# A change to a kernel

A Trainium2 kernel in Tile for eight cores. Each change is traced through the code before it is run; then its result is given, and at the end why.

## The inputs

From the reference program:

~~~python
D_MODEL = 2048
BATCH = 1
SEQ = 256
DEPTH = 2
N_A_LAYERS = DEPTH // 2
N_B_LAYERS = DEPTH - N_A_LAYERS
N_META = 16
D_FF = 4 * D_MODEL
GDN_HEAD_DIM = 128
GDN_QK_HEADS = D_MODEL // 128
GDN_V_HEADS = 2 * GDN_QK_HEADS
GDN_QK_DIM = GDN_QK_HEADS * GDN_HEAD_DIM
GDN_V_DIM = GDN_V_HEADS * GDN_HEAD_DIM
GDN_CONV_DIM = 2 * GDN_QK_DIM + GDN_V_DIM
GDN_IN_DIM = GDN_CONV_DIM + GDN_V_DIM + 2 * GDN_V_HEADS
GDN_CONV_K = 4
CHUNK = 64
DIFF_HEADS = D_MODEL // 256
DIFF_QK_DIM = 128
DIFF_V_DIM = 2 * DIFF_QK_DIM
DIFF_Q_DIM = DIFF_HEADS * 2 * DIFF_QK_DIM
DIFF_KV_DIM = DIFF_Q_DIM + DIFF_HEADS * DIFF_V_DIM
ROT_DIM = DIFF_QK_DIM // 4
ROPE_THETA = 500000.0
Q_BLOCK = 128
EPS = 1e-6
kernel_name = 'yoco_gdn_diffattn_hybrid'
_drawn_inputs = setup_float32
def setup_float32(seed: int = 0) -> dict:
    key = jax.random.key(0)
    ks = jax.random.split(key, 17)
    f32 = jnp.float32
    def dense(k, shape, fan_in):
        return jax.random.normal(k, shape, f32) * fan_in ** -0.5
    def gain(k, shape):
        return 1.0 + 0.05 * jax.random.normal(k, shape, f32)
    x = jax.random.normal(ks[0], (BATCH, SEQ, D_MODEL), f32)
    meta_tokens = jax.random.normal(ks[1], (N_META, D_MODEL), f32)
    norm_gains = gain(ks[2], (DEPTH, 4, D_MODEL))
    mlp_w_up = dense(ks[3], (DEPTH, D_MODEL, D_FF), D_MODEL)
    mlp_w_down = dense(ks[4], (DEPTH, D_FF, D_MODEL), D_FF)
    gdn_w_in = dense(ks[5], (N_A_LAYERS, D_MODEL, GDN_IN_DIM), D_MODEL)
    gdn_conv_w = dense(ks[6], (N_A_LAYERS, GDN_CONV_K, GDN_CONV_DIM), GDN_CONV_K)
    gdn_a_log = jnp.log(jax.random.uniform(ks[7], (N_A_LAYERS, GDN_V_HEADS), f32, 1.0, 16.0))
    dt = jnp.exp(jax.random.uniform(ks[8], (N_A_LAYERS, GDN_V_HEADS), f32,
                                    math.log(1e-3), math.log(1e-1)))
    gdn_dt_bias = dt + jnp.log(-jnp.expm1(-dt))
    gdn_o_norm = gain(ks[9], (N_A_LAYERS, GDN_HEAD_DIM))
    gdn_w_out = dense(ks[10], (N_A_LAYERS, GDN_V_DIM, D_MODEL), GDN_V_DIM)
    kv_norm = gain(ks[11], (D_MODEL,))
    w_kv = dense(ks[12], (D_MODEL, DIFF_KV_DIM), D_MODEL)
    diff_w_q = dense(ks[13], (N_B_LAYERS, D_MODEL, DIFF_Q_DIM), D_MODEL)
    diff_lambda = 0.1 * jax.random.normal(ks[14], (N_B_LAYERS, 4, DIFF_QK_DIM), f32)
    diff_subln = gain(ks[15], (N_B_LAYERS, DIFF_V_DIM))
    diff_w_o = dense(ks[16], (N_B_LAYERS, DIFF_HEADS * DIFF_V_DIM, D_MODEL), DIFF_HEADS * DIFF_V_DIM)
    return {'x': x, 'meta_tokens': meta_tokens, 'norm_gains': norm_gains,
            'mlp_w_up': mlp_w_up, 'mlp_w_down': mlp_w_down,
            'gdn_w_in': gdn_w_in, 'gdn_conv_w': gdn_conv_w, 'gdn_a_log': gdn_a_log,
            'gdn_dt_bias': gdn_dt_bias, 'gdn_o_norm': gdn_o_norm, 'gdn_w_out': gdn_w_out,
            'kv_norm': kv_norm, 'w_kv': w_kv, 'diff_w_q': diff_w_q, 'diff_lambda': diff_lambda,
            'diff_subln': diff_subln, 'diff_w_o': diff_w_o}
def setup_float32(seed=0):
    import zlib
    import numpy as np
    out = dict(_drawn_inputs(seed))
    spreads = {}
    factors = {'diff_lambda': 14.21}
    for name, (base, spread) in spreads.items():
        noise = np.random.default_rng([zlib.crc32(name.encode()), seed]).standard_normal(out[name].shape)
        drawn = base * np.exp(spread * noise) if base else spread * noise
        out[name] = __import__('jax').numpy.asarray(drawn.astype(out[name].dtype))
    for name, factor in factors.items():
        out[name] = (out[name] * factor).astype(out[name].dtype)
    return out
def setup_inputs():
    return {k: jnp.asarray(v).astype(jnp.bfloat16) for k, v in setup_float32(0).items()}
~~~

## The kernel

This version passes the check below. Parts that the changes do not touch are left out, as marked.

~~~python
import math
import ml_dtypes
import numpy as np
import concourse.bass as bass
from concourse import mybir
BF = mybir.dt.bfloat16
F32 = mybir.dt.float32
ALU = mybir.AluOpType
ACTF = mybir.ActivationFunctionType
AX = mybir.AxisListType
ALL8 = ("core_a", "core_b", "hbm")
GROUPS = [list(range(8))]
D = 2048
KT = 16
EPS = 1e-6
NEG = -1e30
LAMBDA_INIT = 0.8 - 0.6 * math.exp(-0.3)
NMETA = 16
LTOT = 272
RING = 37
def input_shard_spec():
    return {
        "mlp_w_up": (None, None, ALL8),
        "mlp_w_down": (None, ALL8, None),
        "gdn_w_out": (None, ALL8, None),
        "gdn_a_log": (None, ALL8),
        "gdn_dt_bias": (None, ALL8),
        "diff_w_q": (None, None, ALL8),
        "diff_w_o": (None, ALL8, None),
    }
def _slot_positions(s):
    if s == 0:
        return np.array([p for r in range(8) for p in [2 * r, 2 * r + 1] + [16 + 16 * r + j for j in range(16)]])
    return np.arange(144, 272)
# ... lines 35 to 63 left out
    names.append([k for k in t if k not in names[0] + names[1]])
# ... lines 65 to 73 left out
    rope = []
# ... lines 75 to 78 left out
    rope = np.concatenate(rope, 1).astype(np.float32)
    return big, off, rope
def kernel(tc, ins, outs):
    nc = tc.nc
    out = outs[0]
    V, A, G, T, SY = nc.vector, nc.scalar, nc.gpsimd, nc.tensor, nc.sync
    big, off, rope_np = _tables()
    big_d = [nc.inline_tensor(b, name="ctab%d" % i) for i, b in enumerate(big)]
    rope_d = nc.inline_tensor(rope_np, name="rtab")
    pid = nc.sync.partition_id()
    import contextlib
    es = contextlib.ExitStack()
    with es:
        P = es.enter_context(tc.sbuf_pool(name="per", bufs=1))
        W = es.enter_context(tc.sbuf_pool(name="wring", bufs=RING))
        S2 = es.enter_context(tc.sbuf_pool(name="scr", bufs=2))
        PM = es.enter_context(tc.psum_pool(name="pmm", bufs=3))
        PG = es.enter_context(tc.psum_pool(name="pg", bufs=5))
        PN = PG
        def st(shape, dt, name):
            return P.tile(shape, dt, name=name)
        SHARE = {
# ... lines 101 to 103 left out
            "xxt": "c3", "nsq": "c3",
            "gr": "c4",
            "osq": "c7", "sg0": "c7", "vT": "c7", "ar": "c7",
            "otg": "c8", "sg1": "c8", "asq": "c8",
            "orr": "c9", "l2sq": "c9", "l2r": "c9", "aw": "c9",
        }
        def sc(shape, dt, tag):
            if tag not in SHARE:
                return S2.tile(shape, dt, name=tag, tag=tag)
            w = 576 if dt == BF else 288
            t = S2.tile([128, w], dt, name=tag, tag=SHARE[tag])
            n = int(np.prod(shape[1:]))
            v = t[0 : shape[0], 0:n]
            return v if len(shape) == 2 else v.rearrange("p (a b) -> p a b", a=shape[1])
        def bank(pool, shape, dt=F32):
            tag = pool.name if hasattr(pool, "name") and isinstance(pool.name, str) else "b"
            t = pool.tile([128, 512] if dt == F32 else [128, 1024], dt, name="bank_%s" % ("f" if dt == F32 else "h"), tag="bank")
            return t
        def pview(pool, p, dims, dt=F32):
            t = bank(pool, None, dt)
            n = int(np.prod(dims))
            v = t[0:p, 0:n]
            if len(dims) == 2:
                return v.rearrange("p (a b) -> p a b", a=dims[0])
            if len(dims) == 3:
                return v.rearrange("p (a b c) -> p a b c", a=dims[0], b=dims[1])
            return v
        def bc(ap, axis, n):
            shape = list(ap.shape)
            shape.insert(axis, n)
            return ap.unsqueeze(axis).to_broadcast(shape)
        rr = [0]
        def evac(o, i):
            rr[0] += 1
            if rr[0] % 2:
                A.copy(o, i)
            else:
                V.tensor_copy(o, i)
# ... lines 142 to 145 left out
        def rsqrt(o, i, e=0, scale=1.0):
            p = o.shape[0]
            shape = list(o.shape)
            n = int(np.prod(shape[1:]))
            t = S2.tile([128, 512], F32, name="lnt", tag="lnt")[0:p, 0:n]
            if len(shape) == 3:
                t = t.rearrange("p (a b) -> p a b", a=shape[1])
            A.activation(t, i, ACTF.Ln, bias=epsc[0:p, e : e + 1], scale=scale)
            A.activation(o, t, ACTF.Exp, scale=-0.5)
        xin = ins["x"]
        meta = ins["meta_tokens"]
        CH = [(0, 16), (16, 128), (144, 128)]
        def wraw():
            return W.tile([128, 1024], BF, name="wu", tag="wu")
        ct = [st([128, b.shape[1]], BF, "ct%d" % i) for i, b in enumerate(big)]
        x_t = []
        for src in (xin[0, 0:128, :], meta[:, :], xin[0, 128:256, :]):
            n = src.shape[0]
            hs_ = [wraw(), wraw()]
            for i in range(2):
                SY.dma_start(out=hs_[i][0:n, :], in_=src[:, i * 1024 : i * 1024 + 1024])
            if not x_t:
                SY.dma_start(out=ct[0][:], in_=big_d[0][:, :])
            x_t.append(hs_)
        x_t = [x_t[1], x_t[0], x_t[2]]
        def C(name, p=128, n=None):
            i, o, w = off[name]
            return ct[i][0:p, o : o + (w if n is None else n)]
        rows1 = st([128, 128], BF, "rows1")
        rows2 = st([1, 128], BF, "rows2")
        rows3 = st([32, 128], BF, "rows3")
        cw = ins["gdn_conv_w"]
        G.dma_start(out=rows1[:], in_=ins["norm_gains"].rearrange("l g (k f) -> (l g k) f", f=128))
        G.dma_start(out=rows2[0:1, :], in_=ins["gdn_o_norm"][:, :])
        albc = st([128, 4], BF, "albc")
        dtbc = st([128, 4], BF, "dtbc")
        G.dma_start(out=albc[:], in_=ins["gdn_a_log"][0, :].partition_broadcast(128))
        G.dma_start(out=dtbc[:], in_=ins["gdn_dt_bias"][0, :].partition_broadcast(128))
        rope = st([32, 544], F32, "rope")
        lamt = st([128, 512], BF, "lamt")
        win = ins["gdn_w_in"]
        wba = st([128, KT, 8], BF, "wba")
        def wunit(src):
            t = W.tile([128, 1024], BF, name="wu", tag="wu")
            a = src.shape[1]
            SY.dma_start(out=t[:].rearrange("p (a b) -> p a b", a=a), in_=src)
            return t
        def wcols256(w2d, c0):
            units = []
            for u in range(4):
                src = w2d[u * 512 : (u + 1) * 512, c0].rearrange("(k p) c -> p k c", p=128)
                units.append(wunit(src))
            return lambda k, j: units[k // 4][:, (k % 4) * 256 + j * 128 : (k % 4) * 256 + j * 128 + 128]
        def transpose_rows(rows, n, name):
            ps = pview(PN, 128, [n], BF)
            T.transpose(ps, rows[0:n, :], C("ident", n, n))
            o = st([128, n], F32, name)
            V.tensor_copy(o[:], ps)
            return o
        qk_w = [wcols256(win[0], bass.ds(pid * 256 + 0, 256))]
        cvr = wraw()[0:4, :]
        r0 = 0
        for base, per in ((0, 256), (2048, 256), (4096, 512)):
            SY.dma_start(out=cvr[:, r0 : r0 + per], in_=cw[0, :, bass.ds(pid * per + base, per)])
            r0 += per
        SY.dma_start(out=ct[1][:], in_=big_d[1][:, :])
        for j, base in ((0, 12288), (4, 12320)):
            SY.dma_start(
                out=wba[:, :, j : j + 4],
                in_=win[0, :, bass.ds(pid * 4 + base, 4)].rearrange("(k p) c -> p k c", p=128),
            )
        qk_w.append(wcols256(win[0], bass.ds(pid * 256 + 2048, 256)))
        gt = transpose_rows(rows1, 128, "gt")
        g2 = transpose_rows(rows2, 1, "g2")
        def gain(l, g):
            o = (l * 4 + g) * 16
            return gt[:, o : o + 16]
        onh = g2[:, 0:1]
        def conv_tap(tile, tap):
            return cvh[:, tile, tap : tap + 1]
        dg = {}
        def make_diag(i):
            dg[i] = S2.tile([128, 2, 4, 128], BF, name="dg", tag=("mact0", "mact1", "recv0_0", "recv0_1")[i], bufs=1)
            for j in range(2):
                for tap in range(4):
                    V.tensor_scalar(dg[i][:, j, tap, :], C("ident"), conv_tap(2 * i + j, tap), None, ALU.mult)
        def silu(o, i, n):
            e = sc([128, 2, 144], F32, "sg0")[:, :, 0:n]
            A.activation(e, i, ACTF.Exp, scale=-1.0)
            V.tensor_scalar(e, e, 1e15, None, ALU.min)
            A.activation(e, e, ACTF.Ln, bias=1.0)
            sg = sc([128, 2, 144], BF, "sg1")[:, :, 0:n]
            A.activation(sg, e, ACTF.Exp, scale=-1.0)
            V.tensor_tensor(o, i, sg, ALU.mult)
        hnS = [
            S2.tile([128, KT, 144], BF, name="hnA", tag="hx0", bufs=1),
            S2.tile([128, KT, 128], BF, name="hnB", tag="hx1", bufs=1),
        ]
        for ci in (1, 0, 2):
            c0, n = CH[ci]
            hn0, h0 = (hnS[1], 0) if ci == 2 else (hnS[0], c0)
            xt = x_t[ci]
            ss = sc([128, 2], F32, "ss")
            xs = [wraw(), wraw()]
            A.activation(xs[0][0:n, :], xt[0][0:n, :], ACTF.Square, accum_out=ss[0:n, 0:1])
            V.scalar_tensor_tensor(xs[1][0:n, :], xt[1][0:n, :], 1.0, xt[1][0:n, :], ALU.mult, ALU.mult, accum_out=ss[0:n, 1:2])
            rs = sc([128, 1], F32, "rs")
            V.tensor_tensor(rs[0:n], ss[0:n, 0:1], ss[0:n, 1:2], ALU.add)
            rsqrt(rs[0:n], rs[0:n], scale=1.0 / D)
            for i in range(2):
                V.tensor_scalar(xs[i][0:n, :], xt[i][0:n, :], rs[0:n], None, ALU.mult)
            for q in range(4):
                ps = pview(PG, 128, [4, n], BF)
                for k in range(4):
                    kk = q * 4 + k
                    T.transpose(ps[:, k, :], xs[kk // 8][0:n, (kk % 8) * 128 : (kk % 8) * 128 + 128], C("ident", n, n))
                if q % 2 == 0 or n < 128:
                    V.tensor_tensor(hn0[:, q * 4 : q * 4 + 4, h0 : h0 + n], ps, bc(gain(0, 0)[:, q * 4 : q * 4 + 4], 2, n), ALU.mult)
                else:
                    for k in range(4):
# ... lines 266 to 268 left out
        for t in range(8):
            T.transpose(cvp[:, t, :], cvr[:, t * 128 : t * 128 + 128], C("ident", 4, 4))
        cvh = st([128, 8, 4], F32, "cvh")
        V.tensor_copy(cvh[:], cvp)
        ba = pview(PN, 128, [3, 8])
        for ci, c0 in enumerate((0, 16, 144)):
# ... lines 275 to 277 left out
        A.activation(th[:], ba[:, :, 0:4], ACTF.Exp, scale=-1.0)
        V.tensor_scalar(th[:], th[:], 1e30, 1.0, ALU.min, ALU.add)
        V.reciprocal(th[:], th[:])
        nbeta = st([128, 3, 4], F32, "nbeta")
        V.tensor_scalar(nbeta[:], th[:], -1.0, None, ALU.mult)
        aa = st([128, 3, 4], F32, "aa")
        V.tensor_tensor(aa[:], ba[:, :, 4:8], bc(dtbc[:], 1, 3), ALU.add)
        ab = st([128, 3, 4], F32, "ab")
        V.scalar_tensor_tensor(ab[:], aa[:], -1.0, aa[:], ALU.mult, ALU.min)
# ... lines 287 to 290 left out
        V.tensor_scalar(aa[:], aa[:], 0.0, None, ALU.max)
        V.tensor_tensor(aa[:], aa[:], ab[:], ALU.add)
        V.tensor_tensor(aa[:], aa[:], bc(ea[:], 1, 3), ALU.mult)
        ghl = st([128, 2, 3, 4], BF, "ghl")
        V.tensor_scalar(ghl[:, 0], aa[:], -1.0, None, ALU.mult)
        V.scalar_tensor_tensor(ghl[:, 1], aa[:], -1.0, ghl[:, 0], ALU.mult, ALU.subtract)
        STR = [(0, 144, 18, [0, 1]), (144, 128, 16, [2])]
        pc = st([128, 8, 3 + LTOT], BF, "pc")
# ... lines 299 to 301 left out
        gz = [st([128, 4, 144], BF, "gzA"), st([128, 4, 128], BF, "gzB")]
        def proj(s, w, ti):
            s0, n = STR[s][0], STR[s][1]
            ps = pview(PM, 128, [2, n])
            for j in range(2):
                for k in range(KT):
                    T.matmul(ps[:, j, :], w(k, j), hnS[s][:, k, :], start=(k == 0), stop=(k == KT - 1))
            return ps
        def conv(s, w, ti):
            s0, n = STR[s][0], STR[s][1]
            ps = proj(s, w, ti)
            A.copy(pc[:, ti : ti + 2, 3 + s0 : 3 + s0 + n], ps)
            cp = pview(PG, 128, [2, n])
            for j in range(2):
                for tap in range(4):
                    T.matmul(cp[:, j, :], dg[ti // 2][:, j, tap, :], pc[:, ti + j, s0 + tap : s0 + tap + n], start=(tap == 0), stop=(tap == 3))
            silu(sl[s][:, ti : ti + 2, :], cp, n)
        def l2(s, ti):
            n = STR[s][1]
            isq = ti == 0
            src = sl[s][:, ti : ti + 2, :]
            sq = sc([128, 2, 144], BF, "l2sq")
            A.activation(sq[:, :, 0:n], src, ACTF.Square)
            ps = pview(PG, 128, [2, n])
            T.matmul(ps, C("o128" if isq else "one"), sq[:, :, 0:n], start=True, stop=True)
            r = sc([128, 2, 144], BF, "l2r")
            rsqrt(r[:, :, 0:n], ps, 1 if isq else 0)
            V.tensor_tensor(kqn[s][:, :, 1 if isq else 0, :], src, r[:, :, 0:n], ALU.mult)
        pre = {0: {}, 1: {}, 2: {}}
        def cp(eng, dst, src):
            if eng:
                V.tensor_copy(dst, src)
            else:
                A.copy(dst, src)
        def two(p):
            return [pview(PG, p, [2, 128]) for _ in range(2)]
        def pre_decay(ci):
            c0, n = CH[ci]
            u = pre[ci]
            g_ = lambda hl, h: ghl[0:n, hl, ci, h : h + 1]
            gr = pview(PG, 128, [4, n])
            for h in range(4):
                for hl in range(2):
                    T.matmul(gr[:, h, :], g_(hl, h).to_broadcast([n, 128]), C("U", n, n), start=(h == 0 and hl == 0), stop=(h == 3 and hl == 1))
            eg = st([128, 4, n], BF, "eg%d" % ci)
            A.activation(eg[:], gr, ACTF.Exp)
            e = pview(PG, n, [4, n])
            T.matmul(e, C("ident", n, n), bc(C("mneg", n, n), 1, 4), start=True, stop=False)
            for hl in range(2):
                T.matmul(e, C("nU", n, n), bc(ghl[0:n, hl, ci, :], 2, n), start=False, stop=False)
            for h in range(4):
                for hl in range(2):
                    T.matmul(e[:, h, :], g_(hl, h).to_broadcast([n, n]), C("U", n, n), start=False, stop=(h == 3 and hl == 1))
            d = st([128, 4, n], BF, "dm%d" % ci)
            A.activation(d[0:n], e, ACTF.Exp)
            bm = st([128, 4, n], BF, "bm%d" % ci)
            for h in range(4):
                V.tensor_scalar(bm[0:n, h, :], C("Ustrict", n, n), nbeta[0:n, ci, h : h + 1], None, ALU.mult)
            dl = st([128, 4], F32, "dl%d" % ci)
            V.tensor_copy(dl[0:n], d[0:n, :, n - 1])
            u["d"], u["eg"], u["bm"], u["dl"] = d, eg, bm, dl
        def pre_inv(s, ci):
            c0, n = CH[ci]
            o = c0 - STR[s][0]
            u = pre[ci]
            d = u["d"]
            kk = pview(PG, n, [2, 2, n])
            for h in range(2):
                T.matmul(kk[:, h, 0], kqn[s][:, h, 0, o : o + n], kqn[s][:, h, 0, o : o + n], start=True, stop=True)
            km = sc([128, 4, 128], BF, "km")
            X = sc([128, 4, 128], BF, "xx")[0:n, :, 0:n]
            for h in range(2):
                hh = slice(2 * h, 2 * h + 2)
                V.tensor_tensor(km[0:n, hh, 0:n], bc(kk[:, h, 0], 1, 2), d[0:n, hh, :], ALU.mult)
            V.tensor_tensor(X, km[0:n, :, 0:n], u["bm"][0:n], ALU.mult)
            xtp = pview(PG, n, [4, n], BF)
            for h in range(4):
                T.transpose(xtp[:, h, :], X[:, h, :], C("ident", n, n))
            XT = sc([128, 4, 128], BF, "xxt")[0:n, :, 0:n]
            cp(ci % 2, XT, xtp)
            yield
            levels = []
            b = 2
            while b < n:
                levels.append(b)
                b *= 2
            if ci == 0:
                pmt = S2.tile([128, 3, 4, n], BF, name="pm0", tag="pm0", bufs=1)
                pm = [pmt[0:n, i] for i in range(3)]
            else:
                tags = [("send0", 2), ("send1", 2), ("recv1_%d" % (ci - 1), 1)]
                pts = [S2.tile([128, 2, 4, 128], BF, name="pm", tag=t_, bufs=b_) for t_, b_ in tags]
                pm = [pts[i // 2][0:n, i % 2] for i in range(6)]
            t1 = sc([128, 4, n], BF, "tw%d" % ci)[0:n]
            t1t = sc([128, 4, n], BF, "twt%d" % ci)[0:n]
            V.tensor_tensor(t1, X, bc(C("lv1", n, n), 1, 4), ALU.mult)
            V.tensor_tensor(t1, t1, bc(C("ident", n, n), 1, 4), ALU.add)
            def mk(i):
                if i < len(levels):
                    V.tensor_tensor(pm[i], XT, bc(C("lvT%d" % levels[i], n, n), 1, 4), ALU.mult)
            mk(0)
            V.tensor_tensor(t1t, XT, bc(C("lv1T", n, n), 1, 4), ALU.mult)
            V.tensor_tensor(t1t, t1t, bc(C("ident", n, n), 1, 4), ALU.add)
            Wt, WtT = t1, t1t
            mk(1)
            yield
            for i, b in enumerate(levels):
                last = b * 2 >= n
                up = pview(PG, n, [4, n])
                for h in range(4):
                    T.matmul(up[:, h, :], pm[i][:, h, :], Wt[:, h, :], start=True, stop=True)
                um = sc([128, 4, n], BF, "um%d" % ci)[0:n]
                cp(ci % 2, um, up)
                tp = pview(PG, n, [4, n])
                T.matmul(tp, C("ident", n, n), Wt, start=True, stop=False)
                for h in range(4):
                    T.matmul(tp[:, h, :], WtT[:, h, :], um[:, h, :], start=False, stop=(h == 3))
                if last:
                    nw = st([128, 4, n], BF, "wt%d" % ci)[0:n]
                else:
                    nw = sc([128, 4, n], BF, "tw%d" % ci)[0:n]
                cp(ci % 2, nw, tp)
                if not last:
                    tpt = pview(PG, n, [4, n])
                    T.matmul(tpt, C("ident", n, n), WtT, start=True, stop=False)
                    for h in range(4):
                        T.matmul(tpt[:, h, :], um[:, h, :], WtT[:, h, :], start=False, stop=(h == 3))
                    nwt = sc([128, 4, n], BF, "twt%d" % ci)[0:n]
                    cp(1 - ci % 2, nwt, tpt)
                    WtT = nwt
                Wt = nw
                mk(i + 2)
                yield
            u["W"] = Wt
        def pre_rest(s, ci):
            c0, n = CH[ci]
            o = c0 - STR[s][0]
            u = pre[ci]
            d, eg = u["d"], u["eg"]
            ke = st([128, 4, n], BF, "ke%d" % ci)
            qe = st([128, 4, n], BF, "qe%d" % ci)
            for h in range(2):
                hh = slice(2 * h, 2 * h + 2)
                if ci:
                    V.tensor_tensor(ke[:, hh, :], bc(kqn[s][:, h, 0, o : o + n], 1, 2), eg[:, hh, :], ALU.mult)
                    V.tensor_tensor(qe[:, hh, :], bc(kqn[s][:, h, 1, o : o + n], 1, 2), eg[:, hh, :], ALU.mult)
            if ci < 2:
                ktp = pview(PG, n, [2, 128], BF)
                for h in range(2):
                    T.transpose(ktp[:, h, :], kqn[s][:, h, 0, o : o + n], C("ident"))
                kts = st([128, 4, 128], BF, "kts%d" % ci)
                for h in range(4):
                    if h % 2:
                        A.activation(kts[0:n, h, :], ktp[:, h // 2, :], ACTF.Copy, scale=u["dl"][0:n, h : h + 1])
                    else:
                        V.tensor_scalar(kts[0:n, h, :], ktp[:, h // 2, :], u["dl"][0:n, h : h + 1], None, ALU.mult)
                u["kts"] = kts
            aq = st([128, 4, n], BF, "aq%d" % ci)
            qk = pview(PG, n, [2, n])
            for h in range(2):
                T.matmul(qk[:, h], kqn[s][:, h, 0, o : o + n], kqn[s][:, h, 1, o : o + n], start=True, stop=True)
                V.tensor_tensor(aq[0:n, 2 * h : 2 * h + 2, :], bc(qk[:, h], 1, 2), d[0:n, 2 * h : 2 * h + 2, :], ALU.mult)
            u["qe"], u["ke"], u["aq"] = qe, ke, aq
        def zproj(s, w, hi):
            n = STR[s][1]
            ps = proj(s, w, None)
            silu(gz[s][:, hi : hi + 2, :], ps, n)
        oT = [st([128, 4, 8, 18], BF, "oTA"), st([128, 4, 8, 16], BF, "oTB")]
        state = [None, None]
        def run_core(s, ci):
            c0, n = CH[ci]
            o = c0 - STR[s][0]
            u = pre[ci]
            S, Ss = state
            u["S"] = S
            rp = two(n)
            r = sc([128, 4, 128], BF, "gr")
            for i in range(2):
                for j in range(2):
                    h = 2 * i + j
                    T.matmul(rp[i][:, j, :], sl[s][:, 4 + h, o : o + n], C("nident"), start=True, stop=(S is None))
                    if S is not None:
                        T.matmul(rp[i][:, j, :], u["ke"][:, h, :], S[:, h, :], start=False, stop=True)
                cp(i, r[0:n, 2 * i : 2 * i + 2], rp[i])
            vp = two(n)
            vn = st([128, 4, 128], BF, "vn%d" % ci)
            for i in range(2):
                for j in range(2):
                    h = 2 * i + j
                    T.matmul(vp[i][:, j, :], u["W"][:, h, :], r[0:n, h, :], start=True, stop=True)
                if i:
                    V.tensor_tensor(vn[0:n, 2:4], vp[1], bc(nbeta[0:n, ci, 2:4], 2, 128), ALU.mult)
                else:
                    for h in (0, 1):
                        A.activation(vn[0:n, h, :], vp[0][:, h, :], ACTF.Copy, scale=nbeta[0:n, ci, h : h + 1])
            u["vn"] = vn
            if ci < 2:
                sp = two(128)
                Sn = st([128, 4, 128], BF, "S%d" % ci)
                for i in range(2):
                    if S is not None:
                        T.matmul(sp[i], C("ident"), Ss[:, 2 * i : 2 * i + 2, :], start=True, stop=False)
                    for j in range(2):
                        h = 2 * i + j
                        T.matmul(sp[i][:, j, :], u["kts"][0:n, h, :], vn[0:n, h, :], start=(S is None), stop=(S is None or j == 1))
                    cp(i, Sn[:, 2 * i : 2 * i + 2], sp[i])
                if ci == 0:
                    Ss = st([128, 4, 128], BF, "Ss")
                    for h in range(4):
                        V.tensor_scalar(Ss[:, h, :], Sn[:, h, :], pre[1]["eg"][:, h, 127:128], None, ALU.mult)
                state[0], state[1] = Sn, Ss
        def run_out(s, ci):
            c0, n = CH[ci]
            o = c0 - STR[s][0]
            u = pre[ci]
            S, vn = u["S"], u["vn"]
            op = pview(PG, 128, [4, n])
            for h in range(4):
                if S is not None:
                    T.matmul(op[:, h, :], S[:, h, :], u["qe"][:, h, :], start=True, stop=False)
                T.matmul(op[:, h, :], vn[0:n, h, :], u["aq"][0:n, h, :], start=(S is None), stop=True)
            sq = sc([128, 4, 128], BF, "osq")
            A.activation(sq[:, :, 0:n], op, ACTF.Square)
            tg = sc([128, 4, 128], BF, "otg")
            V.scalar_tensor_tensor(tg[:, :, 0:n], op, onh, gz[s][:, :, o : o + n], ALU.mult, ALU.mult)
            np_ = pview(PG, 128, [4, n])
            T.matmul(np_, C("od128"), sq[:, :, 0:n], start=True, stop=True)
            rr_ = sc([128, 4, 128], BF, "orr")
            rsqrt(rr_[:, :, 0:n], np_)
            if ci == 0:
                dst = oT[s][:, :, :, 0:2]
                w = 2
            elif ci == 1:
                dst = oT[s][:, :, :, 2:18]
                w = 16
            else:
                dst = oT[s][:, :, :, :]
                w = 16
            V.tensor_tensor(
                dst,
                tg[:, :, 0:n].rearrange("p h (r t) -> p h r t", t=w),
                rr_[:, :, 0:n].rearrange("p h (r t) -> p h r t", t=w),
                ALU.mult,
            )
        for ci in range(3):
            pre_decay(ci)
        for s in (0, 1):
            for blk, ti in ((0, 0), (1, 2)):
                if s == 0:
                    make_diag(blk)
                conv(s, qk_w[blk], ti)
                l2(s, ti)
        for _ in pre_inv(0, 0):
            pass
        live = [pre_inv(0, 1), pre_inv(1, 2)]
        while live:
            live = [g for g in live if next(g, 1) != 1]
        pre_rest(0, 0)
        pre_rest(0, 1)
        pre_rest(1, 2)
        v_w = [wcols256(win[0], bass.ds(pid * 512 + 4096 + 256 * b, 256)) for b in range(2)]
        for s in (0, 1):
            for b in range(2):
                if s == 0:
                    make_diag(2 + b)
                conv(s, v_w[b], 4 + 2 * b)
            for ci in STR[s][3]:
                run_core(s, ci)
        SY.dma_start(out=ct[2][:], in_=big_d[2][:, :])
        z_w = [wcols256(win[0], bass.ds(pid * 512 + 8192 + 256 * b, 256)) for b in range(2)]
        for s in (0, 1):
            for b in range(2):
                zproj(s, z_w[b], 2 * b)
            for ci in STR[s][3]:
                run_out(s, ci)
        SY.dma_start(out=rope[:], in_=rope_d[:, :])
        SY.dma_start(out=rows3[0:16, :], in_=ins["kv_norm"].rearrange("(k f) -> k f", f=128))
        SY.dma_start(out=rows3[16:18, :], in_=ins["diff_subln"].rearrange("o (k f) -> (o k) f", f=128))
        SY.dma_start(out=lamt[:], in_=ins["diff_lambda"].rearrange("o a b -> (o a b)").partition_broadcast(128))
        h_own = [st([128, KT, 18], F32, "hA"), st([128, KT, 16], F32, "hB")]
        for s in (0, 1):
            nt = STR[s][2]
            for q in range(2):
                xo = wraw()
                cols = slice(q * 1024, q * 1024 + 1024)
                if s == 0:
                    SY.dma_start(out=xo[0:2, :], in_=meta[bass.ds(pid * 2, 2), cols])
                    SY.dma_start(out=xo[2:18, :], in_=xin[0, bass.ds(pid * 16, 16), cols])
                else:
                    SY.dma_start(out=xo[0:16, :], in_=xin[0, bass.ds(pid * 16 + 128, 16), cols])
                ps = pview(PN, 128, [8, nt], BF)
                for k in range(8):
                    T.transpose(ps[:, k, :], xo[0:nt, k * 128 : (k + 1) * 128], C("ident", nt, nt))
                V.tensor_copy(h_own[s][:, q * 8 : q * 8 + 8, :], ps)
        def row_parallel(s, nt, w, nk, rhs, send):
            n = 8 * nt
            per = 512 // n
            for half in range(2):
                o = 0
                while o < 8:
                    m = min(per, 8 - o)
                    ps = pview(PM, 128, [m, n])
                    for j in range(m):
                        for k in range(nk):
                            T.matmul(ps[:, j, :], w(k, half * 8 + o + j), rhs(k), start=(k == 0), stop=(k == nk - 1))
                    dst = send[half][:, :, o : o + m, :].rearrange("p r o t -> p o r t")
                    evac(dst, ps.rearrange("p o (r t) -> p o r t", t=nt))
                    o += m
                yield half
        def bcast_r(r, nt):
            return bc(r, 1, KT)
        def rms(x_sb, nt):
            sq = sc([128, KT, 18], BF, "nsq")
            A.activation(sq[:, :, 0:nt], x_sb, ACTF.Square)
            ps = pview(PN, 128, [nt])
            for k in range(KT):
                T.matmul(ps, C("od2048"), sq[:, k, 0:nt], start=(k == 0), stop=(k == KT - 1))
            r = sc([128, 18], F32, "nr")
            rsqrt(r[:, 0:nt], ps)
            return r[:, 0:nt]
        cnt = [0]
        def sublayer(s, nt, produce, gpost, gpre, hsl, final=False):
            cnt[0] += 1
            tagn = "%d" % cnt[0]
            send = [S2.tile([128, 8, 8, 18], BF, name="send", tag="send%d" % i) for i in range(2)]
            send = [t[:, :, :, 0:nt] if nt == 18 else t[:].rearrange("p r o t -> p (r o t)")[:, 0 : 64 * nt].rearrange("p (r o t) -> p r o t", r=8, o=8) for t in send]
            recv = [S2.tile([128, 8, 8 * nt], BF, name="recv", tag="recv%d_%d" % (s, i), bufs=1) for i in range(2)]
            if final:
                hx = S2.tile([128, 2, 1024], BF, name="hxf", tag="hx%d" % s, bufs=1)
                hs = [S2.tile([128, 128], BF, name="hsf", tag="hsf%d" % q) for q in range(2)]
            else:
                hx = S2.tile([128, 8, KT * nt], BF, name="hx", tag="hx%d" % s, bufs=1)
                hs = S2.tile([128, KT * nt], BF, name="hs", tag="hs%d" % s)
            with tc.collective(replica_groups=GROUPS, shared_outs=[recv[0][:], recv[1][:], hx[:]], sems=4 if final else 3, stream="s%d" % s) as cc:
                m = pview(PN, 128, [KT, nt])
                for half in produce(send):
                    inc = cc.remote_dma_broadcast_einops(
                        recv[half][:], send[half].rearrange("p r o t -> p r (o t)"), remote_sem=cc.sems[half], rearrange="R p S f -> S p R f"
                    )
                    cc.wait_inc(cc.sems[half], inc, acquire=[recv[half][:]])
                for half in range(2):
                    for r in range(8):
                        T.matmul(
                            m[:, half * 8 : half * 8 + 8, :], C("ident"), recv[half][:, r, :],
                            start=(r == 0), stop=(r == 7),
                        )
                r1 = rms(m, nt)
                mg = sc([128, KT, 18], F32, "mg")[:, :, 0:nt]
                V.tensor_tensor(mg, m, bc(gpost, 2, nt), ALU.mult)
                V.tensor_tensor(mg, mg, bcast_r(r1, nt), ALU.mult)
                h = hsl
                V.tensor_tensor(h, h, mg, ALU.add)
                if not final:
                    r2 = rms(h, nt)
                    hv = hs[:].rearrange("p (k t) -> p k t", k=KT)
                    if gpre is not None:
                        hg = sc([128, KT, 18], F32, "hg")[:, :, 0:nt]
                        V.tensor_tensor(hg, h, bc(gpre, 2, nt), ALU.mult)
                    else:
                        hg = h
                    V.tensor_tensor(hv, hg, bcast_r(r2, nt), ALU.mult)
                else:
                    tp = pview(PN, 128, [2, 128], BF)
                    hb = sc([128, KT, 16], BF, "hb")
                    V.tensor_copy(hb[:], h)
                    for q in range(2):
                        T.transpose(tp[:, q, :], hb[:, q * 8 : q * 8 + 8, :], C("ident"))
                    A.copy(hs[0][:], tp[:, 0])
                    V.tensor_copy(hs[1][:], tp[:, 1])
                if final:
                    for q in range(2):
                        inc = cc.remote_dma_broadcast_einops(hx[:, q, :], hs[q][:].rearrange_multi_partition("(k t) f -> k t f", k=8), remote_sem=cc.sems[2 + q], repeat="R k t f -> S (R t) (k f)")
                        cc.wait_inc(cc.sems[2 + q], inc, acquire=[hx[:, q, :]])
                else:
                    inc = cc.remote_dma_broadcast_einops(hx[:], hs[:], remote_sem=cc.sems[2], repeat="R p f -> S p R f")
                    cc.wait_inc(cc.sems[2], inc, acquire=[hx[:]])
            return hx
        def wrows(w2d, nk):
            units = {}
            for half in range(2):
                for k in range(nk):
                    units[half, k] = wunit(w2d[k * 128 : (k + 1) * 128, half * 1024 : half * 1024 + 1024].unsqueeze(1))
            return lambda k, o: units[o // 8, k][:, (o % 8) * 128 : (o % 8) * 128 + 128]
        def wup(w2d):
            units = [wunit(w2d[k * 128 : (k + 1) * 128, :].unsqueeze(1)) for k in range(KT)]
            return lambda k, o: units[k][:, o * 128 : o * 128 + 128]
        def hxk(hx, nt, k):
            return hx[:].rearrange("p r (k t) -> p r k t", k=KT)[:, :, k, :]
        wo_w = wrows(ins["gdn_w_out"][0], 4)
        hx = [None, None]
        for s in (0, 1):
            nt = STR[s][2]
            def prod(send, s=s, nt=nt):
                yield from row_parallel(s, nt, wo_w, 4, lambda k: oT[s][:, k], send)
            hx[s] = sublayer(s, nt, prod, gain(0, 1), gain(0, 2), h_own[s][:])
        def mlp(l, nts, gpost, gpre, hsl, final=False):
            uw = wup(ins["mlp_w_up"][l])
            dw = wrows(ins["mlp_w_down"][l], 8)
            res = []
            acts = []
            for s in (0, 1):
                nt = nts[s]
                n = 8 * nt
                act = S2.tile([128, 8, n], BF, name="mact", tag="mact%d" % s, bufs=1)
                per = 512 // n
                o = 0
                while o < 8:
                    m = min(per, 8 - o)
                    ps = pview(PM, 128, [m, n])
                    for j in range(m):
                        for k in range(KT):
                            T.matmul(ps[:, j, :], uw(k, o + j), hxk(hx[s], nt, k), start=(k == 0), stop=(k == KT - 1))
                    rl = sc([128, 576], BF, "rl")
                    rv_ = rl[:, 0 : m * n].rearrange("p (a b) -> p a b", a=m)
                    A.activation(rv_, ps, ACTF.Relu)
                    V.tensor_tensor(act[:, o : o + m, :], rv_, rv_, ALU.mult)
                    o += m
                acts.append(act)
            for s in (0, 1):
                def prod(send, s=s):
                    yield from row_parallel(s, nts[s], dw, 8, lambda k: acts[s][:, k, :], send)
                res.append(sublayer(s, nts[s], prod, gpost, gpre, hsl[s], final))
            return res
        hx = mlp(0, (18, 16), gain(0, 3), None, [h_own[0][:], h_own[1][:]])
        lamp = st([128, 2, 128], F32, "lamp")
        lv = lamt[:].rearrange("p (a b c) -> p a b c", a=2, b=2)
        V.tensor_tensor(lamp[:], lv[:, :, 0, :], lv[:, :, 1, :], ALU.mult)
        lams = st([128, 2], F32, "lams")
        V.tensor_reduce(lams[:], lamp[:], AX.X, ALU.add)
        A.activation(lams[:], lams[:], ACTF.Exp)
        nlam = st([128, 1], F32, "nlam")
        V.tensor_tensor(nlam[:], lams[:, 1:2], lams[:, 0:1], ALU.subtract)
        V.tensor_scalar(nlam[:], nlam[:], -LAMBDA_INIT, None, ALU.add)
        g3 = transpose_rows(rows3, 18, "g3")
        kvn = g3[:, 0:16]
        subg = st([128, 2], F32, "subg")
        V.tensor_scalar(subg[:], g3[:, 16:18], 1.0 - LAMBDA_INIT, None, ALU.mult)
        def fold(blocks, gains):
            return blocks
        def wcols_folded(w2d, c0, gn):
            units = []
            for u in range(4):
                src = w2d[u * 512 : (u + 1) * 512, c0].rearrange("(k p) c -> p k c", p=128)
                t = wunit(src)
                tv = t[:].rearrange("p (k c) -> p k c", k=4)
                for k in range(4):
                    V.tensor_scalar(tv[:, k], tv[:, k], gn[:, u * 4 + k : u * 4 + k + 1], None, ALU.mult)
                units.append(t)
            return lambda k, j: units[k // 4][:, (k % 4) * 256 + j * 128 : (k % 4) * 256 + j * 128 + 128]
        wkv = ins["w_kv"]
        k_w = wcols_folded(wkv, bass.ds(pid * 256, 256), kvn)
        q_w = wcols_folded(ins["diff_w_q"][0], slice(0, 256), gain(1, 0))
        v_w2 = wcols_folded(wkv, bass.ds(pid * 256 + 2048, 256), kvn)
        wo2 = wrows(ins["diff_w_o"][0], 2)
        kTs = [st([128, 2, 144], BF, "kTA"), st([128, 2, 128], BF, "kTB")]
        vts = []
        RO = [(0, 144), (288, 416)]
        h1 = [h_own[0][:, :, 2:18], h_own[1][:]]
        def roped(s, nt, w, q_only, dst):
# ... lines 761 to 765 left out
            for j in range(2):
                for k in range(KT):
                    T.matmul(ps[:, j, :], w(k, j), hv[:, :, k, t0:full], start=(k == 0), stop=(k == KT - 1))
            A.copy(dst, ps)
            pp = pview(PG, 32, [2, n])
            T.matmul(pp, C("perm"), dst, start=True, stop=True)
            c0, s0 = RO[s]
            cs = rope[:, c0 : c0 + 8 * full].rearrange("p (r t) -> p r t", t=full)[:, :, t0:full]
            sn = rope[:, s0 : s0 + 8 * full].rearrange("p (r t) -> p r t", t=full)[:, :, t0:full]
            t2 = sc([32, 2, 144], F32, "rt2")
            t1_ = sc([32, 2, 144], F32, "rt1")
            for j in range(2):
                V.tensor_tensor(t2[:, j, 0:n].rearrange("p (r t) -> p r t", t=nt), pp[:, j].rearrange("p (r t) -> p r t", t=nt), sn, ALU.mult)
                V.tensor_tensor(t1_[:, j, 0:n].rearrange("p (r t) -> p r t", t=nt), ps[0:32, j].rearrange("p (r t) -> p r t", t=nt), cs, ALU.mult)
            V.tensor_tensor(dst[0:32], t1_[:, :, 0:n], t2[:, :, 0:n], ALU.add)
        for s in (0, 1):
            ntk = STR[s][2]
            n = 8 * ntk
            roped(s, ntk, k_w, False, kTs[s][:])
            qT = S2.tile([128, 2, 128], BF, name="qT", tag="qT")
            roped(s, 16, q_w, True, qT[:])
            ps = pview(PM, 128, [2, n])
            for j in range(2):
                for k in range(KT):
                    T.matmul(ps[:, j, :], v_w2(k, j), hxk(hx[s], ntk, k), start=(k == 0), stop=(k == KT - 1))
            vT = sc([128, 2, 144], BF, "vT")
            A.copy(vT[:, :, 0:n], ps)
            tiles = [(0, 128), (128, 16)] if s == 0 else [(0, 128)]
            for o, m in tiles:
                vp = pview(PG, m, [256], BF)
                for j in range(2):
                    T.transpose(vp[:, j * 128 : (j + 1) * 128], vT[:, j, o : o + m], C("ident"))
                vt = st([128, 256], BF, "vt%d_%d" % (s, o))
                V.tensor_copy(vt[0:m, :], vp)
                vts.append((s, o, m, vt))
            nk = 144 if s == 0 else 272
            ex = sc([128, 2, 272], F32, "ex")
            mx = sc([128, 2], F32, "mx")
            sm = sc([128, 2], F32, "sm")
            for mp in range(2):
                sp = pview(PG, 128, [nk])
                if s == 0:
                    T.matmul(sp, C("ident"), C("mA"), start=True, stop=False)
# ... lines 809 to 841 left out
            oa = S2.tile([128, 2, 128], BF, name="oa", tag="oa")
            for j in range(2):
                V.scalar_tensor_tensor(oa[:, j, :], op[:, j, :], subg[:, j : j + 1], ar[:], ALU.mult, ALU.mult)
            def prod(send, oa=oa, s=s):
                yield from row_parallel(s, 16, wo2, 2, lambda k: oa[:, k, :], send)
# ... lines 847 to 851 left out
~~~

## The check

Each version is built for the chip and then run in the instruction-level simulator with its race detector on. The run must end, and the outputs must be finite and agree with the reference within bounds. A version can fail by a data race, a semaphore race, a deadlock, NaN or inf, wrong values, a read of memory that it has not written, or a refusal by the build. The simulator fills memory that was never written with NaN and refuses most reads of bytes that still belong to an earlier tile. Tile gives a tile its slot at its first write; tiles of one tag take their slots in the order in which the code first writes them, while other ready work may be reordered; a deadlock over slots is found when the kernel is built. The race detector takes semaphore waits and drains, with what follows from them, as order. Queue order serves between TensorE's matmuls and transposes, except in the row-tile case below; on another engine it does not order a compute instruction's write after an earlier compute instruction's read, whatever the distance. It also counts as data races, when nothing orders them, two engines on one PSUM bank and 32-partition quadrant, reads included; two matmuls from different row tiles of one tiling mode into one bank and quadrant; and two Pool instructions in which different Q7 cores both read or both write the same 16 partitions, the cores being counted from each operand's start partition. A wait on an engine's compute instruction covers its earlier compute instructions. Most reads of SBUF or PSUM bytes last written under another tensor's name are refused, padding included.

## Change 1, to the kernel above

~~~diff
--- before.py
+++ after.py
@@ -202,7 +202,7 @@
             o = st([128, n], F32, name)
             V.tensor_copy(o[:], ps)
             return o
-        qk_w = [wcols256(win[0], bass.ds(pid * 256 + 0, 256))]
+        qk_w = [None, wcols256(win[0], bass.ds(pid * 256 + 2048, 256))]
         cvr = wraw()[0:4, :]
         r0 = 0
         for base, per in ((0, 256), (2048, 256), (4096, 512)):
@@ -214,7 +214,7 @@
                 out=wba[:, :, j : j + 4],
                 in_=win[0, :, bass.ds(pid * 4 + base, 4)].rearrange("(k p) c -> p k c", p=128),
             )
-        qk_w.append(wcols256(win[0], bass.ds(pid * 256 + 2048, 256)))
+        qk_w[0] = wcols256(win[0], bass.ds(pid * 256 + 0, 256))
         gt = transpose_rows(rows1, 128, "gt")
         g2 = transpose_rows(rows2, 1, "g2")
         def gain(l, g):
@@ -225,7 +225,7 @@
             return cvh[:, tile, tap : tap + 1]
         dg = {}
         def make_diag(i):
-            dg[i] = S2.tile([128, 2, 4, 128], BF, name="dg", tag=("mact0", "mact1", "recv0_0", "recv0_1")[i], bufs=1)
+            dg[i] = S2.tile([128, 2, 4, 128], BF, name="dg", tag=("recv0_0", "recv0_1", "mact0", "mact1")[i], bufs=1)
             for j in range(2):
                 for tap in range(4):
                     V.tensor_scalar(dg[i][:, j, tap, :], C("ident"), conv_tap(2 * i + j, tap), None, ALU.mult)
@@ -378,7 +378,7 @@
             for h in range(4):
                 T.transpose(xtp[:, h, :], X[:, h, :], C("ident", n, n))
             XT = sc([128, 4, 128], BF, "xxt")[0:n, :, 0:n]
-            cp(ci % 2, XT, xtp)
+            cp(ci == 2, XT, xtp)
             yield
             levels = []
             b = 2
@@ -411,7 +411,7 @@
                 for h in range(4):
                     T.matmul(up[:, h, :], pm[i][:, h, :], Wt[:, h, :], start=True, stop=True)
                 um = sc([128, 4, n], BF, "um%d" % ci)[0:n]
-                cp(ci % 2, um, up)
+                cp(ci == 2, um, up)
                 tp = pview(PG, n, [4, n])
                 T.matmul(tp, C("ident", n, n), Wt, start=True, stop=False)
                 for h in range(4):
@@ -420,14 +420,13 @@
                     nw = st([128, 4, n], BF, "wt%d" % ci)[0:n]
                 else:
                     nw = sc([128, 4, n], BF, "tw%d" % ci)[0:n]
-                cp(ci % 2, nw, tp)
+                A.copy(nw, tp)
                 if not last:
                     tpt = pview(PG, n, [4, n])
-                    T.matmul(tpt, C("ident", n, n), WtT, start=True, stop=False)
                     for h in range(4):
-                        T.matmul(tpt[:, h, :], um[:, h, :], WtT[:, h, :], start=False, stop=(h == 3))
+                        T.matmul(tpt[:, h, :], um[:, h, :], WtT[:, h, :], start=True, stop=True)
                     nwt = sc([128, 4, n], BF, "twt%d" % ci)[0:n]
-                    cp(1 - ci % 2, nwt, tpt)
+                    V.tensor_tensor(nwt, tpt, WtT, ALU.add)
                     WtT = nwt
                 Wt = nw
                 mk(i + 2)
@@ -545,10 +544,9 @@
             )
         for ci in range(3):
             pre_decay(ci)
-        for s in (0, 1):
-            for blk, ti in ((0, 0), (1, 2)):
-                if s == 0:
-                    make_diag(blk)
+        for blk, ti in ((1, 2), (0, 0)):
+            make_diag(blk)
+            for s in (0, 1):
                 conv(s, qk_w[blk], ti)
                 l2(s, ti)
         for _ in pre_inv(0, 0):
@@ -560,24 +558,10 @@
         pre_rest(0, 1)
         pre_rest(1, 2)
         v_w = [wcols256(win[0], bass.ds(pid * 512 + 4096 + 256 * b, 256)) for b in range(2)]
-        for s in (0, 1):
-            for b in range(2):
-                if s == 0:
-                    make_diag(2 + b)
-                conv(s, v_w[b], 4 + 2 * b)
-            for ci in STR[s][3]:
-                run_core(s, ci)
         SY.dma_start(out=ct[2][:], in_=big_d[2][:, :])
+        for b in range(2):
+            make_diag(2 + b)
         z_w = [wcols256(win[0], bass.ds(pid * 512 + 8192 + 256 * b, 256)) for b in range(2)]
-        for s in (0, 1):
-            for b in range(2):
-                zproj(s, z_w[b], 2 * b)
-            for ci in STR[s][3]:
-                run_out(s, ci)
-        SY.dma_start(out=rope[:], in_=rope_d[:, :])
-        SY.dma_start(out=rows3[0:16, :], in_=ins["kv_norm"].rearrange("(k f) -> k f", f=128))
-        SY.dma_start(out=rows3[16:18, :], in_=ins["diff_subln"].rearrange("o (k f) -> (o k) f", f=128))
-        SY.dma_start(out=lamt[:], in_=ins["diff_lambda"].rearrange("o a b -> (o a b)").partition_broadcast(128))
         h_own = [st([128, KT, 18], F32, "hA"), st([128, KT, 16], F32, "hB")]
         for s in (0, 1):
             nt = STR[s][2]
@@ -691,9 +675,21 @@
         hx = [None, None]
         for s in (0, 1):
             nt = STR[s][2]
+            for b in range(2):
+                conv(s, v_w[b], 4 + 2 * b)
+            for ci in STR[s][3]:
+                run_core(s, ci)
+            for b in range(2):
+                zproj(s, z_w[b], 2 * b)
+            for ci in STR[s][3]:
+                run_out(s, ci)
             def prod(send, s=s, nt=nt):
                 yield from row_parallel(s, nt, wo_w, 4, lambda k: oT[s][:, k], send)
             hx[s] = sublayer(s, nt, prod, gain(0, 1), gain(0, 2), h_own[s][:])
+        SY.dma_start(out=rope[:], in_=rope_d[:, :])
+        SY.dma_start(out=rows3[0:16, :], in_=ins["kv_norm"].rearrange("(k f) -> k f", f=128))
+        SY.dma_start(out=rows3[16:18, :], in_=ins["diff_subln"].rearrange("o (k f) -> (o k) f", f=128))
+        SY.dma_start(out=lamt[:], in_=ins["diff_lambda"].rearrange("o a b -> (o a b)").partition_broadcast(128))
         def mlp(l, nts, gpost, gpre, hsl, final=False):
             uw = wup(ins["mlp_w_up"][l])
             dw = wrows(ins["mlp_w_down"][l], 8)
~~~

### Trace

1. Hunks in order.
 - `qk_w`: the key block (`+2048`) is loaded before `cvr` and the query block after it. Tag "wu", 4 units each.
 - `make_diag`: dg0/dg1 move to recv0_0/recv0_1; dg2/dg3 move to mact0/mact1.
 - `pre_inv`: `XT` and `um` are evacuated by V only for ci 2, else by A. `nw` always goes through A.
 - `pre_inv`, `tpt`: the identity matmul goes, each head becomes its own group, and `WtT` is added by V during evacuation.
 - qk loop: block outside, s inside, key block first.
 - v convs, `run_core`, `zproj`, `run_out` and the small DMAs (rope, rows3, lamt) leave their old place. `make_diag(2)` and `make_diag(3)` come before `z_w`.
 - `hx` loop: each s now does convs, core, z, out and sublayer. The small DMAs follow it.

2. Does the swapped list serve the right block? `qk_w = [None, ...]` puts the key weights at 1, and `qk_w[0] = ...` fills 0 before any conv. The loop `((1, 2), (0, 0))` calls `conv(s, qk_w[1], 2)` with dg[1], whose taps are `conv_tap(2 + j)`, covering tiles 2 and 3. Then `qk_w[0]`, dg[0] and tiles 0 and 1. `l2` chooses by `isq = ti == 0`. The pairs match.

3. Convolution history: for s=1, tap 0 reads `pc` from column 144, where data columns start at 3. Columns 144..146 hold positions 141..143, written by the s=0 `A.copy` into columns 3..146. In the qk loop s=0 precedes s=1 within each block. In the `hx` loop the v convs of s=0 stand a whole sublayer earlier. `pc` is in the bufs=1 pool under its own name, so nothing overwrites it between. The initialisation of columns 0..2 is left out and untouched.

4. dg tags. dg[2] and dg[3] are read by `conv(0, ...)` and again by `conv(1, ...)`, the latter after sublayer 0. Does sublayer 0 take their slots? It takes recv0_0, recv0_1, send0, send1, hx0 and hs0. The mact tags are next taken in `mlp`, after conv s=1. dg[0] and dg[1], in the recv0 slots, are last read in the qk loop, before sublayer 0. With the old mapping the sublayer would have needed a slot still to be read; the remapping removes that. Sizes: dg is 2·4·128·2 = 2048 bytes, recv0 and mact0 2304, mact1 2048; no slot grows.

5. hx tags. Sublayer 0 takes hx0, earlier `hnS[0]`. Its readers are the `ba` matmuls and `proj(0, ...)` for q, k, v and z, all before sublayer 0 in code. `hnS[1]` in hx1 is read by v and z of s=1, before sublayer 1 takes hx1. Can a faster core write recv0 or hx0 here while this core still reads the old tile? Those buffers are declared in `shared_outs=[recv[0][:], recv[1][:], hx[:]]`, and the old tiles' readers all precede that declaration. For recv1_0 and recv1_1 the earlier tiles are the pm tiles of ci 1 and 2, finished in `pre_inv`. The send slots also held pm tiles, finished there too.

6. Weight ring, 37 slots, in first-write order: x_t 1–6, key weights 7–10, cvr 11, query weights 12–15, xs 16–21, v 22–29, z 30–37, xo 38–41, wo 42–49. xo and wo need 12 slots of earlier tiles; x_t, key weights, cvr, query weights and xs, 21 tiles, are all last read by the end of the qk loop. Is there a slot cycle now that v and z remain live across sublayer 0? Sublayer 0 takes no ring slot. The next claims are mlp up, 50–65, and down, 66–81. Old 22–37 are last read in s=1's convs and z projections, and wo in sublayer 1's `row_parallel`, all before mlp in code. Up and down together hold 32 ≤ 37. No cycle.

7. PSUM. PG has 5 banks. Sublayer 0's `m` needs 16·18·4 = 1152 bytes and is first written after recv arrives. Conv 1's `cp` tile comes later in the tag's order. What `m` waits for, besides slots of earlier tiles, is this core's and the peers' sends, made from s=0 work and from work that comes before the `hx` loop in code. No later s=1 bank is needed to produce them, so there is no circular wait within a core or across cores. PM's proj tiles are released by `A.copy` or `silu` at once.

8. `tpt`: four groups share a bank, each `start=True, stop=True` on columns of its own. The Trainium skill on PSUM says that a first matmul clears written-bits over the bank but not data. No head accumulates again afterwards, so all four products remain. The sum is algebraically unchanged: identity times `WtT` was `WtT`.
 `V.tensor_tensor(nwt, tpt, WtT, ALU.add)` has one PSUM input, one SBUF input and shape [n,4,n] throughout. The skill's limit of one PSUM tensor input for VectorE is kept.

9. Does the V add lengthen a lifetime? `WtT` is now read while `nwt` is written, so both need slots. If "twt%d" has its own tag, `S2` gives bufs=2: level 0 uses t1t and nwt, level 1 takes t1t's slot after that add, and so on through the middle levels; the last level makes no nwt. The SHARE lines 101–103 are left out, so whether these names share a slot tag is unseen and is not guessed at. The visible entries contain no tw or twt.

10. `tp` still opens with the identity over the whole bank, then adds per head with `start=False`. `A.copy(nw, tp)` reads PSUM legally. `cp(ci == 2, ...)` selects V on True. Waits for the changed engines come from the tile dependencies.

11. `run_core`/`run_out` order. For s=0: core 0, core 1, z, out 0, out 1. `u["S"]`, `vn` and `gz[0]` are written before `run_out`. For s=1, `state` holds S1 from persistent tile "S1". `oT[0]` is full before `row_parallel` s=0. Scratch in c7, c8 and c9 dies inside each function, so interleaving the sublayer's scratch holds no slot across it.

12. Moved DMAs: rope is first read in `roped`, rows3 in `transpose_rows(rows3, 18, "g3")`, lamt at `lamp`, all after mlp 0. The ct[2] load now precedes v and z work, still before any reader that followed it earlier. `make_diag(2)` reads `cvh`, complete for all 8 tiles.

13. Weighing: no definite failure found. The riskiest new access is dg[2]/dg[3] read after sublayer 0, closed by the tag tuple `("recv0_0", "recv0_1", "mact0", "mact1")[i]`. The residual risk is the unseen sharing in step 9, which could turn the longer `WtT` life into a slot deadlock. The forecast is a pass.

Verdict before the run: it passes the check (chance of passing: 83 in 100).

### Result

The version passed the check.

## Why change 1 passed

A near version deadlocked:

~~~text
concourse.bass_interp.DeadlockException: Deadlock detected!
Tile recv_1555 (needed by I-1560, InstRemoteDMABroadcastHostgenTriggerAnt from kernel.py::616) is waiting for a slot of tag 'recv0_0' of pool 'scr' (bufs=1); all of that tag's slots are held by dg_1168.
Tile recv_1556 (needed by I-1560, InstRemoteDMABroadcastHostgenTriggerAnt from kernel.py::616) is waiting for a slot of tag 'recv0_1' of pool 'scr' (bufs=1); all of that tag's slots are held by dg_1177.
[cut]
~~~

From that version to this one:

~~~diff
--- before.py
+++ after.py
@@ -226,5 +226,5 @@
         dg = {}
         def make_diag(i):
-            dg[i] = S2.tile([128, 2, 4, 128], BF, name="dg", tag=("mact0", "mact1", "recv0_0", "recv0_1")[i], bufs=1)
+            dg[i] = S2.tile([128, 2, 4, 128], BF, name="dg", tag=("recv0_0", "recv0_1", "mact0", "mact1")[i], bufs=1)
             for j in range(2):
                 for tap in range(4):
@@ -346,8 +346,11 @@
             eg = st([128, 4, n], BF, "eg%d" % ci)
             A.activation(eg[:], gr, ACTF.Exp)
-            e = gr[0:n]
-            T.matmul(e, C("ident", n, n), bc(C("mneg", n, n), 1, 4), start=False, stop=False)
+            e = pview(PG, n, [4, n])
+            T.matmul(e, C("ident", n, n), bc(C("mneg", n, n), 1, 4), start=True, stop=False)
             for hl in range(2):
-                T.matmul(e, C("nU", n, n), bc(ghl[0:n, hl, ci, :], 2, n), start=False, stop=(hl == 1))
+                T.matmul(e, C("nU", n, n), bc(ghl[0:n, hl, ci, :], 2, n), start=False, stop=False)
+            for h in range(4):
+                for hl in range(2):
+                    T.matmul(e[:, h, :], g_(hl, h).to_broadcast([n, n]), C("U", n, n), start=False, stop=(h == 3 and hl == 1))
             d = st([128, 4, n], BF, "dm%d" % ci)
             A.activation(d[0:n], e, ACTF.Exp)
~~~

The danger was a diagonal kept across a collective. `make_diag(2)` and `make_diag(3)` run before the `hx` loop, `conv(0, ...)` reads them, `sublayer(0, ...)` then claims `recv0_0` and `recv0_1` (bufs=1), and only afterwards does `conv(1, ...)` read them again. The line that keeps this right is `tag=("recv0_0", "recv0_1", "mact0", "mact1")[i]`: dg[2] and dg[3] sit in the mact slots, next claimed in `mlp` after both v convs, and dg[0] and dg[1] are last read in the qk loop.

The near version had `("mact0", "mact1", "recv0_0", "recv0_1")[i]`. It also differed in `pre_decay`, where `e` reused the bank of `gr`; that hunk touches no recv or mact tag. Its message names `recv_1555` and `recv_1556`, needed by I-1560, waiting for slots held by `dg_1168` and `dg_1177`. Reordering likely could not run the s=1 conv early: its `cp` takes a PG "bank" tile behind sublayer 0's `m`, which is written only from recv. That closes the cycle recv, dg, conv 1, bank, `m`, recv; the message is cut before those links.

The message fits the deciding rule: a bufs=1 slot stays held until its tile's readers are done. In the starting kernel the old mapping was safe because both v convs preceded every sublayer.

On a chip. No chip run of this version is shown, and a pass in the simulator leaves that open.

The trace in hindsight. The forecast was right. Step 4 decided it: it compared the last reader of each diagonal with the next claim on its tag and saw that under the old mapping the sublayer "would have needed a slot still to be read", which the near version's deadlock bears out. Step 7 noted the bank order, `m` before conv 1's `cp`, that likely keeps the s=1 conv from running early. Step 9's doubt rested on the left-out SHARE lines; the pass settles that no slot deadlock arose there.

To carry over. When work is moved behind a collective and a scratch tile stays live across it, check that the tile's bufs=1 tag is not one the collective claims, and whether bank order lets the tile's last reader run first.
